# A change to a kernel

A Trainium2 kernel in raw Bass. Each change is traced through the code before it is run; then its result is given, and at the end why.

## The inputs

From the reference program:

~~~python
D_MODEL = 1024
BATCH = 1
SEQ = 256
DEPTH = 2
D_MIX = 2 * D_MODEL
SSD_WIDTH = D_MIX // 2
SSD_HEAD_DIM = 64
SSD_HEADS = SSD_WIDTH // SSD_HEAD_DIM
SSD_GROUPS = 2
SSD_STATE = 64
SSD_CONV = 4
SSD_CHUNK = 128
D_XBC = SSD_WIDTH + 2 * SSD_GROUPS * SSD_STATE
D_SSD_IN = SSD_WIDTH + D_XBC + SSD_HEADS
MLSTM_WIDTH = D_MIX // 4
MLSTM_HEAD_DIM = 128
MLSTM_HEADS = MLSTM_WIDTH // MLSTM_HEAD_DIM
MLSTM_CONV = 4
MLSTM_CHUNK = 128
D_MLSTM_IN = 2 * MLSTM_WIDTH + 2 * MLSTM_HEADS
RWKV_WIDTH = D_MIX // 4
RWKV_HEAD_DIM = 64
RWKV_HEADS = RWKV_WIDTH // RWKV_HEAD_DIM
RWKV_DECAY_RANK = 64
RWKV_AAA_RANK = 64
RWKV_GATE_RANK = 128
D_RWKV_IN = 3 * RWKV_WIDTH + RWKV_DECAY_RANK + RWKV_AAA_RANK + RWKV_GATE_RANK
D_IN = D_SSD_IN + D_MLSTM_IN + D_RWKV_IN
D_FF = 2816
FFN_HALF = 0.5
EPS = 1e-6
RWKV_GN_EPS = 64e-5
_first_inputs = first_inputs
_narrow_inputs = first_inputs
CTX_LEN = 256
GRID_W = 64
N_MIXERS = 2
FFN_DIM = 2816
N_FOURIER_GROUPS = 4
RET_HEADS = 4
N_MOD = 9
def setup_inputs(seed=0):
    out = dict(first_inputs(seed))
    for name, value in second_inputs(seed + 1).items():
        if name != "x":
            out[name + "_2"] = value
    return out
def setup_inputs(seed=0):
    import zlib
    import numpy as np
    out = dict(_drawn_inputs(seed))
    spreads = {}
    factors = {'ctx_2': 7.327,
     'c_ctx_2': 6.366,
     'ada_b_2': 8.0,
     'norm_g_2': 8.0,
     'final_g_2': 7.871,
     'four_b_2': 64.0,
     'ret_decay_2': 7.111}
    for name, (base, spread) in spreads.items():
        noise = np.random.default_rng([zlib.crc32(name.encode()), seed]).standard_normal(out[name].shape)
        drawn = base * np.exp(spread * noise) if base else spread * noise
        out[name] = jnp.asarray(drawn.astype(out[name].dtype))
    for name, factor in factors.items():
        out[name] = (out[name] * factor).astype(out[name].dtype)
    return out
~~~

## The kernel

This version passes the check below. Parts that the changes do not touch are left out, as marked.

~~~python
from contextlib import ExitStack
import numpy as np
import concourse.bass as bass
from concourse import mybir
F32 = mybir.dt.float32
F32R = mybir.dt.float32r
ALU = mybir.AluOpType
ACT = mybir.ActivationFunctionType
AX = mybir.AxisListType.X
P = 128
DECAY = float(np.exp(-0.5))
COLS1 = [("n1", 8), ("nm", 8), ("n2", 8), ("cw", 56), ("cb", 14), ("sn", 8), ("mn", 4), ("mu", 14),
         ("w0", 4), ("a0", 4), ("kk", 4), ("ka", 4), ("rk", 4), ("lw", 4), ("lb", 4)]
NCOL1 = sum(n for _, n in COLS1)
NCOLS = 2 * NCOL1 + 2 * 24 + 2 * 72 + 32
MASKS = ["ident", "tri", "ones", "negT", "neg", "bones", "l2", "l2t", "l4", "l8", "l16", "l32", "l64", "i2"]
RAW = 8
# ... lines 18 to 23 stand in the diff
        self.sem, self.n, self.at, self.counting = sem, 0, {}, True
class Part:
    def __init__(self, line, who):
        self.line, self.who = line, who
    def mark(self, *key):
        line = self.line
        line.n += 1
        if line.counting:
            line.at[(self.who, *key)] = line.at[(self.who, "end")] = line.n
        return line.sem, 1
    def __getitem__(self, key):
        key = (self.who, *key) if isinstance(key, tuple) else (self.who, key)
        return self.line.sem, self.line.at.get(key, 1) if self.line.counting else self.line.at[key]
    def ran(self):
        return (self.who, "end") in self.line.at
class Loads:
    def __init__(self, sem, count=1):
        self.sem, self.all = sem, (sem, 16 * count)
    def mark(self):
        return self.sem, 16
class Counting:
    def matmul(self, *a, **k):
        return self
    transpose = activation = tensor_tensor = tensor_scalar = scalar_tensor_tensor = tensor_copy = matmul
    tensor_reduce = reciprocal = memset = tensor_tensor_scan = dma_start = then_inc = matmul
class Engine:
    def __init__(self, eng, chained):
        self.eng, self.chained, self.seen, self.before = eng or Counting(), chained, {}, None
        self.counting = eng is None
    def wait_ge(self, sem, n):
        if n > self.seen.get(sem.name, 0):
            self.seen[sem.name] = n
            if not self.counting:
                self.eng.wait_ge(sem, n)
    def __call__(self):
        if self.chained and self.before:
            self.wait_ge(*self.before)
        return self.eng
    def mark(self, part, *key):
        inc = part.mark(*key)
        self.before = part.line.sem, part.line.n
        return inc
def mm(p, o, l, r, start=True, stop=True):
    return p().matmul(o, l, r, start=start, stop=stop, skip_group_check=True)
def mm3(p, o, wh, wl, xh, xl, start, stop):
    mm(p, o, wh, xh, start, False)
    mm(p, o, wh, xl, False, False)
    return mm(p, o, wl, xh, False, stop)
def bc(a, n):
    return a.unsqueeze(1).broadcast_to([a.shape[0], n, a.shape[1]])
def bl(a, n):
    return a.unsqueeze(2).broadcast_to([a.shape[0], a.shape[1], n])
def v256(b):
    return b[:, :].rearrange("p (a b) -> p a b", b=256)
def v128(b):
    return b[:, :].rearrange("p (a b) -> p a b", b=128)
def v64(b):
    return b[:, :].rearrange("p (a b) -> p a b", b=64)
def half(c):
    return slice((c % 2) * 256, (c % 2) * 256 + 256)
class Map:
    def __init__(self, nc, at, over=""):
        self.nc, self.at, self.name = nc, at, over
    def take(self, name, *shape, dt=F32):
        t = self.nc.alloc_sbuf_tensor_at(self.name + name, [P, *shape], dt, offset=self.at)
        self.at += (4 * int(np.prod(shape)) + 31) // 32 * 32
        assert self.at <= END
        return t[tuple(ALL for _ in range(len(shape) + 1))]
    def over(self, name):
        return Map(self.nc, self.at, self.name + name)
    def split(self, name, *shape):
        return self.take(name + "_h", *shape, dt=F32R), self.take(name + "_l", *shape, dt=F32R)
class Core:
    def __init__(self, nc, A, ctx):
        self.nc, self.A, self.ctx = nc, A, ctx
        self.lines, self.stages, self.order, self.opening = {}, {}, [], {}
        m = Map(nc, (nc.sbuf_base + LINE - 1) // LINE * LINE)
        at = [m.at + 8192 * i for i in range(5)] + [END - 8192 * (2 + i) for i in range(RAW - 5)]
        m.at = at[4] + 8192
        self.raw = [Map(nc, at[i]).take(f"raw{i}", 2048) for i in range(RAW)]
        self.far = at[3]
        self.lo = [Map(nc, at[i]).take(f"lo{i}", 2048, dt=F32R) for i in range(RAW)]
        self.hi = [m.take(f"hi{i}", 2048, dt=F32R) for i in range(2)]
        self.xt = m.take("xt", 2, 1024)
        self.msk = m.take("msk", len(MASKS), 128)
        self.mask2 = m.take("mask2", 2, 128)
        self.scanm = m.take("scanm", 256)
        self.cols = m.take("cols", NCOLS)
        self.rows = m.take("rows", 120)
        self.mods = m.take("mods", 2, 72, 2)
        self.gcol = m.take("gcol", 3, 2, 8)
        self.growt = m.take("grow", 128)
        self.st = m.take("st", 512)
        self.silb = m.take("silb", 2, 1024)
# ... lines 118 to 124 stand in the diff
        self.lvl = [self.msk[:, 8 + i, :] for i in range(5)]
        self.i2 = self.msk[:, 13, 0:64]
        self.onesrow = self.msk[0:1, 2, :]
        c2 = 2 * NCOL1
        self.ng2 = self.cols[:, c2:c2 + 48].rearrange("p (l j c) -> p l j c", l=2, j=3)
        self.ab2 = self.cols[:, c2 + 48:c2 + 192].rearrange("p (l c) -> p l c", l=2)
        self.heads = self.cols[:, c2 + 192:c2 + 224].rearrange("p (c h) -> p c h", h=8)
        self.sct = self.st[:, 256:272].rearrange("p (c v) -> p c v", v=2)
        self.xa = [self.xt[:, t, :] for t in range(2)]
        self.ring = [Loads(self.sem(f"ring{i}")) for i in range(RAW)]
        self.wac, self.wdv = Part(self.line("w", "hi"), 0), Part(self.line("w", "lo"), 0)
    def sem(self, name):
        return self.ctx.enter_context(self.nc.semaphore("s_" + name))
    def line(self, kind, engine):
        key = f"{kind}_{engine}"
        if key not in self.lines:
            self.lines[key] = Line(self.sem(key))
        return self.lines[key]
    def at(self, offset, name, *shape):
        return Map(self.nc, self.free + offset).take(name, *shape)
    def split(self, offset, name, *shape):
        return Map(self.nc, self.free + offset).split(name, *shape)
    def area(self, his=2):
        return Map(self.nc, self.free + (8192 if his == 3 else 0))
    def col(self, l, name, i=0, n=1):
        at = l * NCOL1
        for nm, w in COLS1:
            if nm == name:
                break
            at += w
        return self.cols[:, at + i:at + i + n]
    def plan(self):
        phase, used, turn, count = {}, [], {}, [0] * RAW
        self.tiles, self.weights, self.phase = [], [], []
        places = 5
        for pos, name in enumerate(self.order):
            s = self.stages[name]
            ph = phase.get(name, 0)
            phase[name] = ph + 1
            self.phase.append(ph)
            places = s.places or places
            for src, width in s.tiles.get(ph, ()):
                n = len(s.mine)
                s.mine.append(len(self.weights) if s.his else len(self.tiles))
                if s.his:
                    self.weights.append((s, n, len(self.tiles), width, pos))
                i = min(range(s.near if n < s.near < 5 else places), key=lambda i: turn.get(i, -1))
                count[i] += 1
                self.tiles.append((src, width, s, n, i, count[i], turn.get(i)))
                turn[i] = len(self.tiles) - 1
            used.append(len(self.weights))
        for name, s in self.stages.items():
            assert phase.get(name, 0) == s.phases, (name, phase.get(name), s.phases)
        self.hislot, last = [], {}
        self.early, self.late = [[] for _ in self.order], [[] for _ in self.order]
        ends = {}
        for pos, name in enumerate(self.order):
            ends[name, self.phase[pos]] = pos
        first = 0
        for w, (s, n, r, width, pos) in enumerate(self.weights):
            if n == 0 and s.spare is not None:
                self.hi.append(s.spare)
                self.hislot.append((len(self.hi) - 1, None))
                self.early[next(i for i, n in enumerate(used) if n + 4 > w)].append(w)
                continue
            else:
                his = s.his_first if n == 0 and s.his_first else s.his
                h, ahead = min(range(his), key=lambda i: last.get(i, -1)), his - 1
                before = last.get(h)
                last[h] = w
                if n in s.hold:
                    first = max(first, ends[s.key, s.hold[n]])
            self.hislot.append((h, before))
# ... lines 198 to 200 left out
            if before is not None:
# ... lines 202 to 208 left out
                if free == first:
                    self.late[first].append(w)
                    continue
            assert first <= pos
            self.early[first].append(w)
# ... lines 214 to 220 left out
    def high(self, w):
        return self.hi[self.hislot[w][0]][:, 0:self.weights[w][3]]
# ... lines 223 to 229 left out
        before = self.hislot[w][1]
# ... lines 231 to 240 left out
        for src, width, s, _, i, _, before in self.tiles:
# ... lines 242 to 252 left out
    def run(self, name, e, split=None):
        going = {}
        for pos, which in enumerate(self.order):
# ... lines 256 to 258 left out
            for w in self.early[pos] if split else ():
                split(e, w)
            next(going[which], None)
            for w in self.late[pos] if split else ():
                split(e, w)
class Stage:
    phases, his, places, since, tail, spare, his_first, near, hold = 1, 0, 0, (), 1, None, 0, 5, {}
    def __init__(self, K, kind, who, after=()):
        self.K, self.after, self.tiles, self.mine, self.last_of = K, after, {}, [], {}
# ... lines 268 to 283 left out
class Setup(Stage):
# ... lines 285 to 290 left out
        K, A = self.K, self.K.A
# ... lines 292 to 301 left out
        K, A = self.K, self.K.A
# ... lines 303 to 311 left out
    def vector(self, v):
        v().memset(self.K.st[:, 500:501], -0.5).then_inc(*v.mark(self.dv, "half"))
# ... lines 314 to 317 left out
    def gpsimd(self, g):
        g.wait_ge(*self.dv["half"])
# ... lines 320 to 334 left out
        K = self.K
# ... lines 336 to 350 left out
class Norm(Stage):
    idle = None
    def __init__(self, K, who, before, rows, hs, xs, o, scale, bias=None, mod=None, turn=None):
        super().__init__(K, "norm", who)
        self.before, self.rows, self.hs, self.scale, self.bias, self.mod = before, rows, hs, scale, bias, mod
        self.xs, self.o = xs, o
# ... lines 357 to 363 left out
        at = 2 * (j % 4) if len(self.rows) == 2 else 2 + 2 * (j % 3)
# ... lines 365 to 371 left out
    def tensor(self, p):
        K = self.K
# ... lines 374 to 379 left out
        p.wait_ge(*self.dv["xs", self.turn[-1]])
        for j, pair in enumerate(self.pairs):
            for m, (c, s) in enumerate(pair):
# ... lines 383 to 385 left out
                for t in range(2):
                    p.wait_ge(*(self.dv if c < 4 else self.ac)["xs", 2 * s + t])
                    x = p().transpose(b[:, t * 128:(t + 1) * 128], self.xs[:, 2 * s + t, c * 128:(c + 1) * 128], K.ident)
                x.then_inc(*p.mark(self.pe, "tr", j, m))
        yield
    def scalar(self, a):
        halves = [slice(0, 512), slice(512, 1024)]
        for i, t in enumerate(self.turn):
            for h, c in enumerate(halves):
                for s in self.before:
                    s.row(a, t, h)
                a().activation(self.xs[:, t, c], self.rows[t][:, c], ACT.Square, scale=1.0 / 32,
# ... lines 398 to 404 left out
        for j, pair in enumerate(self.pairs):
# ... lines 406 to 416 left out
            a().activation(self.hs[0][self.part(j)], self.out(j), ACT.Copy).then_inc(*a.mark(self.ac, "hi", j))
        yield
    def scaled_act(self, a, t):
        a.wait_ge(*self.po["r", t])
        a().activation(self.xs[:, t, 512:1024], self.rows[t][:, 512:1024], ACT.Copy,
                       scale=self.r[:, t:t + 1]).then_inc(*a.mark(self.ac, "xs", t))
    def scaled_dve(self, v, t):
        v.wait_ge(*self.po["r", t])
        v().tensor_scalar(self.xs[:, t, 0:512], self.rows[t][:, 0:512], self.r[:, t:t + 1], None,
                          ALU.mult).then_inc(*v.mark(self.dv, "xs", t))
# ... lines 427 to 451 left out
        K, at = self.K, 8 * (3 * j + 1)
# ... lines 453 to 455 left out
    def low(self, v, j):
        v.wait_ge(*self.ac["hi", j])
        v().tensor_tensor(self.hs[1][self.part(j)], self.out(j), self.hs[0][self.part(j)].bitcast(F32),
# ... lines 459 to 466 left out
class GateRows(Stage):
    phases = 2
    def __init__(self, K, l, after, bank):
        super().__init__(K, "grow", f"grow{l}", [after])
        self.l, self.bank = l, bank
        self.rows = K.nc.dram_tensor(f"grows{l}", (48, 128), F32, kind="Internal").ap()
        self.out = Loads(K.sem(f"grows{l}"))
    def vector(self, v):
        K = self.K
# ... lines 476 to 490 left out
        K = self.K
# ... lines 492 to 511 left out
class Gated:
    def __init__(self, gates, rows, rot):
        self.gates, self.rows, self.rot = gates, rows, rot
    def vector(self, v, s, k, t, h, bank):
        c = slice(h * 512, (h + 1) * 512)
        o = self.rot[:, h, :]
        self.gates.done(v)
        v().tensor_tensor(o, bank[:, :], self.gates.gb[:, t // 2, c], ALU.mult).then_inc(*v.mark(s.dv, "out", k, t, h))
# ... lines 520 to 523 left out
class Half:
    gates = None
# ... lines 526 to 536 left out
class Ffn(Stage):
    def __init__(self, K, who, norm, finish, gu, down, parts, nt, rot, hf):
        super().__init__(K, "ffn", who)
        self.norm, self.finish, self.parts, self.nt = norm, finish, parts, nt
        self.his, self.places = (3, 8) if nt == 2 else (2, 7)
        self.rot, self.hf, self.tail, self.loads = rot, hf, nt, ()
        ph, j, n = 0, 0, 0
        self.groups, self.hold = [], {}
        for k, count in enumerate(parts):
# ... lines 546 to 553 left out
            self.groups.append(groups)
# ... lines 555 to 565 left out
        at = 4 * (k % 2) + 2 * (j % 2)
# ... lines 567 to 573 left out
    def tensor(self, p):
        K, nt, N, hs, hf = self.K, self.nt, 128 * self.nt, self.norm.hs, self.hf
        self.enter(p)
        n, J = 0, 0
        for k, count in enumerate(self.parts):
            for j in range(count):
# ... lines 580 to 586 left out
                for h, o in enumerate(self.pair(k, J)):
                    for c in range(8):
                        if J == 0:
                            self.norm.ready(p, c)
                        x = mm3(p, o, wh[:, c, h, :], wl[:, c, h, :], hs[0][:, c, 0:N], hs[1][:, c, 0:N], c == 0, c == 7)
# ... lines 592 to 596 left out
            if k == 0 and self.finish.gates:
                p.wait_ge(*self.finish.gates.rows.ac["row"])
            for group in self.groups[k]:
# ... lines 600 to 605 left out
                for at, ((i, chunk), t) in enumerate(order):
# ... lines 607 to 612 left out
                    for h in range(2):
                        c = slice(h * 512, (h + 1) * 512)
                        x = mm3(p, self.back(k, t, h)[:, :], hf[0][:, j, rows], hf[1][:, j, rows], wh[:, c], wl[:, c],
# ... lines 616 to 627 left out
    def scalar(self, a):
        N = 128 * self.nt
# ... lines 630 to 633 left out
        for k, count in enumerate(self.parts):
            for j in range(count):
                s = self.rot[:, J % 3, :]
# ... lines 637 to 644 left out
                a().activation(self.hf[0][:, j, 0:N], s, ACT.Copy).then_inc(*a.mark(self.ac, "hi", J))
# ... lines 646 to 654 left out
    def vector(self, v):
        N = 128 * self.nt
        self.enter(v)
        J = 0
        for k, count in enumerate(self.parts):
            for j in range(count):
                s = self.rot[:, J % 3, :]
# ... lines 662 to 664 left out
                v.wait_ge(*self.ac["hi", J])
                v().tensor_tensor(self.hf[1][:, j, 0:N], s, self.hf[0][:, j, 0:N].bitcast(F32),
# ... lines 667 to 678 left out
class RowNorm(Stage):
    phases = 2
    def __init__(self, K, who, before, gain, junk, src, result=None, ctx=None):
        super().__init__(K, "rows", who)
        self.before, self.gain, self.junk, self.src, self.result, self.ctx = before, gain, junk, src, result, ctx
# ... lines 684 to 692 left out
    def scalar(self, a):
        K = self.K
        for t in range(2):
            for h in range(2):
# ... lines 697 to 699 left out
                a().activation(self.junk[:, t, c], K.xa[t][:, c], ACT.Square, scale=1.0 / 32,
# ... lines 701 to 708 left out
    def vector(self, v):
        K = self.K
        v.wait_ge(*self.loaded.all)
        for t in range(2):
# ... lines 713 to 717 left out
            for h in range(2):
                c = slice(512 * h, 512 * h + 512)
                v().scalar_tensor_tensor(out=K.xa[t][:, c], in0=K.xa[t][:, c], scalar=r, in1=self.gain[:, c], op0=ALU.mult,
                                         op1=ALU.mult).then_inc(*v.mark(self.dv, "x", t, h))
            yield
    def store(self, sp):
        o = self.result.rearrange("o (t p) d -> t p (o d)", p=P)
        for t in range(2):
            for h in range(2):
                c = slice(512 * h, 512 * h + 512)
                sp.wait_ge(*self.dv["x", t, h])
                sp().dma_start(o[t][:, c], self.K.xa[t][:, c]).then_inc(*self.stored.mark())
        sp.wait_ge(*self.stored.all)
class Mixer:
    def __init__(self, K, l):
# ... lines 733 to 738 left out
        self.hx = m.split(who + "hx", 8, 256)
        self.gl = m.take(who + "gl", 256)
        assert m.at == K.free + ROWS
        far = Map(K.nc, K.far)
# ... lines 743 to 746 left out
        self.ys = out.split("ys", 16, 256)
# ... lines 748 to 764 left out
        self.S = scan.take("S", 4, 4, 64)
        self.SA, self.Yb, self.Yc = (scan.take(n, 16, 64) for n in ("SA", "Yb", "Yc"))
        self.Xt = Map(K.nc, first).take(who + "Xt", 2, 1024)
        self.zt = Map(K.nc, first + 8192).take(who + "zt", 2, 1024)
        self.sw = Map(K.nc, first + 16384).take(who + "sw", 3, 4, 128)
        self.ot = Map(K.nc, first + 24576).take(who + "ot", 2, 512)
        rest = Map(K.nc, first + 28672).over(who + "rest")
# ... lines 772 to 780 left out
        xt, zt = (Map(K.nc, first + i).split(who + f"ys{i}", 4, 256) for i in (0, 8192))
        rows = [(self.hx[0], self.hx[1], 4), (*xt, 0), (*zt, 0), (self.hx[0], self.hx[1], 0)]
        self.yc = [[part[:, first4 + j, :] for part in (hi, lo)] for hi, lo, first4 in rows for j in range(4)]
# ... lines 784 to 797 left out
        self.l, self.M, self.norm = l, M, norm
# ... lines 799 to 810 left out
        A, l, small = self.K.A, self.l, self.M.small
# ... lines 812 to 816 left out
        K = self.K
# ... lines 818 to 829 left out
        K, us = self.K, self.M.us
# ... lines 831 to 841 left out
class Prep(Stage):
# ... lines 843 to 852 left out
    def tensor(self, p):
        K, M, ps = self.K, self.M, self.K.ps
        t1, A, D = M.t[1], self.ac, self.dv
# ... lines 856 to 858 left out
        for j, name in enumerate(("w", "a")):
            rows = slice(64 * j, 64 * j + 64)
            for c in range(4):
                mm(p, ps[2 * j + c // 2][:, half(c)], M.small[rows, c * 128:(c + 1) * 128],
# ... lines 863 to 872 left out
        for c in range(4):
            mm(p, ps[c // 2][:, half(c)], M.spread[0:8, c, :], M.t[2][0:8, 0, :]).then_inc(*p.mark(self.pe, "rn", c))
# ... lines 875 to 877 left out
        for c in range(4):
            mm(p, ps[2 + c // 2][:, half(c)], K.bones, M.t[3][:, c, :]).then_inc(*p.mark(self.pe, "rk", c))
# ... lines 880 to 905 left out
    def scalar(self, a):
        K, M, l, ps = self.K, self.M, self.l, self.K.ps
# ... lines 908 to 914 left out
        for c in range(4):
            a.wait_ge(*self.pe["w", c | 1])
            a().activation(M.sgw[:, c, :], ps[c // 2][:, half(c)], ACT.Sigmoid,
                           bias=K.col(l, "w0", c)).then_inc(*a.mark(self.ac, "w", c))
        yield
        for c in range(4):
            a.wait_ge(*self.pe["a", c | 1])
            a().activation(M.ab[:, c, :], ps[2 + c // 2][:, half(c)], ACT.Sigmoid,
# ... lines 923 to 943 left out
        K, M, l, ps = self.K, self.M, self.l, self.K.ps
# ... lines 945 to 1002 left out
class Inv(Stage):
# ... lines 1004 to 1007 left out
    def tensor(self, p):
        K, M, ps = self.K, self.M, self.K.ps
        E, D, A, G = self.pe, self.dv, self.ac, self.po
        self.enter(p)
        for T in range(2):
# ... lines 1013 to 1073 left out
            for i in range(2):
# ... lines 1075 to 1079 left out
                for h in range(8):
                    c, j = divmod(h, 2)
                    hs, os = slice(h * 64, (h + 1) * 64), slice(64 * j, 64 * j + 64)
                    mm(p, b[os, c * 128:c * 128 + 64], M.nT[rs, T * 8 + h, 0:64], M.bet[rs, T, hs])
                    mm(p, b[os, c * 128 + 64:c * 128 + 128], M.cht[rs, T, hs], M.vt[rs, T, hs], True, False)
                    x = mm(p, b[os, c * 128 + 64:c * 128 + 128], M.bet[rs, T, hs], M.nT[rs, T * 8 + h, 64:128],
# ... lines 1086 to 1089 left out
        K, M, ps = self.K, self.M, self.K.ps
# ... lines 1091 to 1114 left out
        K, M, ps, D = self.K, self.M, self.K.ps, self.dv
# ... lines 1116 to 1164 left out
        K, M, G = self.K, self.M, self.po
# ... lines 1166 to 1196 left out
        K, M, ps, E, D = self.K, self.M, self.K.ps, self.pe, self.dv
        S = M.S
# ... lines 1199 to 1281 left out
        K, M, l, ps, E, D = self.K, self.M, self.l, self.K.ps, self.pe, self.dv
        S = M.S
# ... lines 1284 to 1330 left out
        self.M, self.norm, self.prep = M, norm, prep
# ... lines 1332 to 1339 left out
        K, M, E, hx = self.K, self.M, self.pe, self.M.hx
# ... lines 1341 to 1383 left out
class RestOut(Stage):
    phases = 25
    def __init__(self, K, l, M, rest, inv):
        super().__init__(K, "rout", f"rout{l}")
# ... lines 1388 to 1390 left out
        K, M, E = self.K, self.M, self.rest.pe
# ... lines 1392 to 1426 left out
    def columns(self, c):
        return self.rest.bank(c // 2)[:, half(c)] if c < 10 else self.M.xm[:, c - 10, :]
    def vector(self, v):
        K, M, D = self.K, self.M, self.dv
# ... lines 1431 to 1452 left out
        v().tensor_scalar(M.nA, M.nA, -1.0, None, ALU.mult).then_inc(*v.mark(D, "A"))
# ... lines 1454 to 1457 left out
class Turned(Stage):
# ... lines 1459 to 1466 left out
    def turn_act(self, a, first, count, banks, name):
        for c in range(count):
            a.wait_ge(*self.pe["back", c // 2])
            a().activation(self.M.yc[first + c][0], self.K.ps[banks[c // 2]][:, half(c)], ACT.Copy,
                           scale=self.K.col(self.l, name, c)).then_inc(*a.mark(self.ac, "hi", c))
    def turn_dve(self, v, first, count, banks, name):
        for c in range(count):
            hi, lo = self.M.yc[first + c]
            v.wait_ge(*self.ac["hi", c | 1])
            v().scalar_tensor_tensor(out=lo, in0=self.K.ps[banks[c // 2]][:, half(c)], scalar=self.K.col(self.l, name, c),
                                     in1=hi.bitcast(F32), op0=ALU.mult, op1=ALU.subtract).then_inc(*v.mark(self.dv, "lo", c))
class Ssd(Turned):
# ... lines 1479 to 1488 left out
        K, M, ps, E, D, A = self.K, self.M, self.K.ps, self.pe, self.dv, self.ac
# ... lines 1490 to 1569 left out
    def scalar(self, a):
        K, M, ps, E, D, A = self.K, self.M, self.K.ps, self.pe, self.dv, self.ac
        self.enter(a)
        for n in range(4):
# ... lines 1574 to 1576 left out
            if n == 1:
                a.wait_ge(*D["en"])
                a().activation(self.wd, self.en, ACT.Exp).then_inc(*a.mark(A, "wd"))
                a().activation(self.xa1, self.acu[:, 16:32], ACT.Exp).then_inc(*a.mark(A, "xa"))
# ... lines 1581 to 1610 left out
        K, M, ps, E, D, A = self.K, self.M, self.K.ps, self.pe, self.dv, self.ac
# ... lines 1612 to 1659 left out
        K, M, T, g, q = self.K, self.M, n // 4, n // 2 % 2, n % 2
# ... lines 1661 to 1669 left out
    def add_across(self, v, g):
        M = self.M
        tmp, x = M.xw[:, g * 512:(g + 1) * 512], M.Xt[:, 1, g * 512:(g + 1) * 512]
        v.wait_ge(*self.ac["xa"])
# ... lines 1674 to 1679 left out
        K, M = self.K, self.M
# ... lines 1681 to 1714 left out
        K, M, ps, E, D, A = self.K, self.M, self.K.ps, self.pe, self.dv, self.ac
# ... lines 1716 to 1801 left out
        K, M, ps, E, D, A = self.K, self.M, self.K.ps, self.pe, self.dv, self.ac
# ... lines 1803 to 1866 left out
        K, M, ps, E, D, A = self.K, self.M, self.K.ps, self.pe, self.dv, self.ac
# ... lines 1868 to 1948 left out
class MixOut(Stage):
# ... lines 1950 to 1954 left out
        self.which = [6, 7, 0, 1, 2, 3, 4, 5]
# ... lines 1956 to 1966 left out
        K = self.K
# ... lines 1968 to 1992 left out
    def vector(self, v):
        self.enter(v)
        for i in range(4):
            hi, lo = self.M.yc[12 + i]
            v.wait_ge(*self.ac["ys", i])
            key = ("ys",) if i == 3 else ("ys", i)
            v().tensor_tensor(lo, self.M.yT[:, 12 + i, :], hi.bitcast(F32), ALU.subtract).then_inc(*v.mark(self.dv, *key))
# ... lines 2000 to 2022 left out
        K, ys = self.K, self.ys
# ... lines 2024 to 2076 left out
class Fourier(Stage):
    his, phases, places, tail = 2, 15, 7, 4
    def __init__(self, K, who, before, l, rows, finish):
        super().__init__(K, "four", who)
        self.before, self.l, self.rows, self.finish = before, l, rows, finish
        self.Z, self.fs = K.at(0, "fZ", 2, 4, 257), K.split(16384, "fs", 8, 512)
        self.wx, self.d2, self.mid = K.at(67584, "fwx", 1024), K.at(63488, "fd2", 2, 512), K.at(71680, "fmid", 256)
        self.wxs = [Map(K.nc, K.free + at).take(f"fwx{at}", 1024, dt=F32R) for at in (12288, 67584)]
        self.hT, self.rot, self.d1 = K.at(72704, "fhT", 8, 256), K.at(80896, "frot", 2, 512), K.at(84992, "fd1", 2, 257)
        self.sines, self.fx = K.at(87104, "fsin", 2, 256), K.split(98304, "fx", 512)
        self.xs = [K.at(0, "fxs0", 2, 1024), K.at(90112, "fxs", 2, 1024)]
# ... lines 2088 to 2100 left out
    def tensor(self, p):
        K, E = self.K, self.pe
        yield
        for s in range(2):
            for i in range(21):
# ... lines 2106 to 2111 left out
                if i < 8:
                    for t in range(2):
                        p.wait_ge(*(self.dv if i < 4 else self.ac)["xs", s, t])
                        x = p().transpose(b[:, t * 128:(t + 1) * 128], self.xs[s][:, t, i * 128:(i + 1) * 128], K.ident)
# ... lines 2116 to 2121 left out
                else:
                    g = i - 16
                    p.wait_ge(*self.second.all)
                    for h in range(2 if g < 4 else 1):
                        for m in range(2):
                            if g < 4:
                                self.emptied(p, 21 * s + 8 + 4 * m + g)
                                z, o = self.Z[:, m, g, h * 128:(h + 1) * 128], b[:, half(h)]
                            else:
                                z, o = self.Z[:, m, :, 256], b[0:4, 0:256]
                            x = mm(p, o, z, self.d2[:, m, half(h)], m == 0, m == 1)
# ... lines 2133 to 2159 left out
    def scalar(self, a):
        K, E, A, l = self.K, self.pe, self.ac, self.l
# ... lines 2162 to 2165 left out
        for s in range(2):
            for i in range(21):
# ... lines 2168 to 2180 left out
                elif i >= 16:
# ... lines 2182 to 2188 left out
                    if g:
                        a.wait_ge(*self.dv["e", n - 1])
                        a().activation(self.fs[0][:, 2 * g - 2:2 * g, half(s)], self.rot[:, (g - 1) % 2, :].rearrange(
                            "p (a b) -> p a b", a=2), ACT.Copy).then_inc(*a.mark(A, "hi", s, g - 1))
                    if g == 4:
                        a.wait_ge(*self.dv["e", n])
                        a().activation(self.fx[0][0:5, half(s)], self.mid[0:5, :], ACT.Copy).then_inc(*a.mark(A, "hi", s, 4))
# ... lines 2196 to 2207 left out
    def squares(self, a, s):
        for t in range(2):
            for h in range(2):
                c = slice(512 * h, 512 * h + 512)
                self.before.row(a, 2 * s + t, h)
                a().activation(self.xs[s][:, t, c], self.rows[2 * s + t][:, c], ACT.Square, scale=1.0 / 32,
                               accum_out=self.ms[:, t, h:h + 1]).then_inc(*a.mark(self.ac, "sq", s, t, h))
    def norm_act(self, a, s):
        for t in range(2):
            a.wait_ge(*self.po["r", s, t])
            a().activation(self.xs[s][:, t, 512:1024], self.rows[2 * s + t][:, 512:1024], ACT.Copy,
                           scale=self.r[:, t:t + 1]).then_inc(*a.mark(self.ac, "xs", s, t))
    def vector(self, v):
        K, E, D, l = self.K, self.pe, self.dv, self.l
# ... lines 2222 to 2226 left out
        for s in range(2):
            for i in range(21):
                n = 21 * s + i
                if self.mine_dve(n):
# ... lines 2231 to 2237 left out
                    elif i < 20:
                        g = i - 16
                        u, sines, o = self.bank(n)[:, 0:256], self.sines[:, g % 2, :], self.rot[:, g % 2, :]
# ... lines 2241 to 2245 left out
                    else:
# ... lines 2247 to 2250 left out
                        v.wait_ge(*self.ac["hi", s, 4])
                        fx = (slice(0, 5), half(s))
# ... lines 2253 to 2271 left out
    def low(self, v, s, g):
        fs = (ALL, slice(2 * g, 2 * g + 2), half(s))
        v.wait_ge(*self.ac["hi", s, g])
        v().tensor_tensor(self.fs[1][fs], self.rot[:, g % 2, :].rearrange("p (a b) -> p a b", a=2),
                          self.fs[0][fs].bitcast(F32), ALU.subtract).then_inc(*v.mark(self.dv, "lo", s, g))
    def norm_dve(self, v, s):
# ... lines 2278 to 2281 left out
        for t in range(2):
            v.wait_ge(*self.po["r", s, t])
            v().tensor_scalar(self.xs[s][:, t, 0:512], self.rows[2 * s + t][:, 0:512], self.r[:, t:t + 1], None,
                              ALU.mult).then_inc(*v.mark(self.dv, "xs", s, t))
# ... lines 2286 to 2297 left out
class Ret(Stage):
# ... lines 2299 to 2301 left out
        self.norm, self.yT = norm, yT
        self.cs = K.area().take("rcs", 2, 256)
        self.far, self.which = m.take("rfar", 2, 4, 256), m.take("rwhich", 2, 2, 256)
# ... lines 2305 to 2316 left out
    def project(self, p, h, kh):
        K, hs = self.K, self.norm.hs
        wh, wl = (w.rearrange("p (k n) -> p k n", k=4) for w in self.ready(p, 6 * h + kh))
        for m in range(2):
            for k in range(4):
# ... lines 2322 to 2324 left out
                mm3(p, K.ps[0][:, m * 256:(m + 1) * 256], wh[:, k, n0:n0 + 128], wl[:, k, n0:n0 + 128],
                    hs[0][:, kk, 0:256], hs[1][:, kk, 0:256], kk == 0 and m == 0, kk == 7)
        for m in range(2):
            if h == 0:
                self.norm.ready(p, 7 if m or kh else 3)
            for k in range(4):
                n0, kk = 256 + m * 128, 4 * kh + k
                x = mm3(p, K.ps[1 + m][:, :], wh[:, k, n0:n0 + 128], wl[:, k, n0:n0 + 128], hs[0][:, kk, :],
                        hs[1][:, kk, :], kk == 0, kk == 7)
        x.then_inc(*p.mark(self.pe, "tile", 6 * h + kh))
    def halves(self, p, h, kh, first, banks):
        K, hs, D, A, n = self.K, self.norm.hs, self.dv, self.ac, 6 * h + first + kh
        wh, wl = (w.rearrange("p (k n) -> p k n", k=4) for w in self.ready(p, n))
        for t, b in enumerate(banks):
# ... lines 2339 to 2345 left out
            for k in range(4):
                kk = 4 * kh + k
                x = mm3(p, K.ps[b][:, :], hs[0][:, kk, c], hs[1][:, kk, c], wh[:, k, :], wl[:, k, :], kk == 0, kk == 7)
        x.then_inc(*p.mark(self.pe, "tile", n))
    def tensor(self, p):
        K, ps, E, D, A = self.K, self.K.ps, self.pe, self.dv, self.ac
# ... lines 2352 to 2354 left out
        for h in range(4):
# ... lines 2356 to 2360 left out
            for tj in range(4):
                keys, c = self.qr[:, 1] if tj < 2 else self.qk[:, 2], slice(tj % 2 * 128, tj % 2 * 128 + 128)
                for m in range(2):
                    x = mm(p, ps[tj // 2][:, half(tj)], keys[:, m, c], self.qr[:, 0, m, :], m == 0, m == 1)
# ... lines 2365 to 2394 left out
        K, ps, E, D, A, C = self.K, self.K.ps, self.pe, self.dv, self.ac, self.K.A
# ... lines 2396 to 2436 left out
        K, ps, E, D, A = self.K, self.K.ps, self.pe, self.dv, self.ac
# ... lines 2438 to 2465 left out
                v.wait_ge(*E["y", h, t])
                v().tensor_copy(y[:, t, :], ps[5 + t][:, :]).then_inc(*v.mark(D, "y", h, t))
            v().tensor_reduce(self.mu, y, AX, ALU.add).then_inc(*v.mark(D, "sum", h))
            v().tensor_scalar(self.mu, self.mu, 1.0 / 512, None, ALU.mult).then_inc(*v.mark(D, "mu", h))
            for t in range(2):
                v().tensor_scalar(y[:, t, :], y[:, t, :], self.mu[:, t:t + 1], None,
                                  ALU.subtract).then_inc(*v.mark(D, "yc", h, t))
            yield
            v.wait_ge(*self.po["r", h])
            for t in range(2):
                v.wait_ge(*A["g", h, t])
                v().scalar_tensor_tensor(out=y[:, t, :], in0=y[:, t, :], scalar=self.va[:, t:t + 1], in1=self.g[:, t, :],
                                         op0=ALU.mult, op1=ALU.mult).then_inc(*v.mark(D, "yn", h, t))
            yield
            yield
    def gpsimd(self, g):
        va = self.va
        self.enter(g)
        yield
        yield
        for h in range(4):
            for _ in range(4):
                yield
            g.wait_ge(*self.ac["sq", h, 1])
            g().tensor_scalar(va, va, 1.0 / 512, 1e-6, ALU.mult, ALU.add).then_inc(*g.mark(self.po, "ms", h))
            g().tensor_tensor(va, va, self.K.st[:, 500:501].broadcast_to([P, 2]), ALU.pow).then_inc(*g.mark(self.po, "r", h))
            yield
            yield
def network(K):
    A, order, stages = K.A, K.order, K.stages
    filled, rows_of = [0], []
    def put(name, stage):
        stages[name], stage.key = stage, name
        return stage
    def run(s):
        order.append(s.key)
    def fill(n=1):
        for _ in range(n):
            if filled[0] < Ada.phases:
                filled[0] += 1
                run(K.ada)
    def fill_to(tiles):
        while filled[0] < min(4 * tiles, Ada.phases):
            fill()
    def ffn(s, gates=(), late=0):
        gates = list(gates)
        for k, count in enumerate(s.parts):
            for j in range(count):
                run(s)
                if s.nt == 4:
                    fill(4)
                elif filled[0] or j > 3:
                    fill()
                if gates and j >= late:
                    run(gates.pop(0))
            for g in s.groups[k]:
                if len(g) == 1:
                    for _ in range(s.nt if g == s.groups[k][-1] else 1):
                        run(s)
                    if s.nt == 2:
                        fill(2)
    def join(s, *norms):
        norm = norms[-1]
        for t in range(s.tail):
            run(s)
            if len(norms) > 1:
                if t:
                    run(norm)
                run(norms[0])
            elif s.tail < 4 or t:
                run(norm)
        if s.tail == 4 or len(norms) > 1:
            run(norm)
# ... lines 2539 to 2549 stand in the diff
            for _ in range(3):
                run(norm)
            run(setup)
        else:
            join(before, norm)
        if (l, which) != (1, 2):
            ffn(s)
        return s
    def mixers(l, before):
        M = Mixer(K, l)
        norm = put(f"mn{l}", Norm(K, f"mn{l}", [before], K.xa, M.hx, K.at(ROWS, f"mn{l}xs", 2, 1024),
                                  K.at(ROWS + 8192, f"mn{l}no", 3, 512), lambda c, s: K.col(l, "nm", c)))
        norm.idle = 0, 14
        prw = put(f"prw{l}", ProjRw(K, l, M, norm))
        prep = put(f"prep{l}", Prep(K, l, M, prw))
        inv = put(f"inv{l}", Inv(K, l, M, prep))
        scan = put(f"scan{l}", Scan(K, l, M, inv))
        rest = put(f"rest{l}", Rest(K, l, M, norm, prep))
        ev = put(f"rout{l}", RestOut(K, l, M, rest, inv))
        ssd = put(f"ssd{l}", Ssd(K, l, M, scan, ev))
        ml = put(f"ml{l}", Mlstm(K, l, M, scan, ev, ssd))
        out = put(f"out{l}", MixOut(K, f"out{l}", M, rest, scan, ssd, ml, A["w_out"][l], Whole(K.xa)))
        def beside(s, *counts):
            for n in counts:
                run(s)
                for i in range(n):
                    run(rest)
        def conv(n=1):
            for _ in range(n):
                run(ev)
        join(before, norm)
        for _ in range(prw.phases):
            run(prw)
        for i in range(4):
            run(rest)
        beside(prep, 0, 4, 6, 6, 2, 4, 2, 0)
        beside(inv, 1, 1)
        conv()
        beside(inv, 1, 1)
        conv()
        beside(inv, 1, 2)
        conv()
        beside(inv, 1, 2)
        conv()
        beside(inv, 1, 1)
        conv()
        beside(inv, 1, 1)
        conv()
        beside(inv, 1, 2)
        conv()
        beside(inv, 2, 1)
        conv()
        beside(inv, 1, 1)
        for i in range(2):
            beside(inv, 1)
            conv()
            beside(inv, 1)
        beside(inv, 1, 1, 1)
        conv()
        beside(inv, 2, 2)
        conv()
        beside(inv, 3)
        beside(scan, 4)
        conv()
        beside(scan, 4)
        conv(2)
        beside(scan, 6)
        conv(7)
        beside(scan, 3, 3, 4, 4)
        conv()
        for i in range(10):
            run(rest)
        beside(scan, 10)
        conv(2)
        for s in "osmsmsmsmsmsmsmsmsmsmsmsmsmsmsmsmomomomomoo":
            run({"s": ssd, "m": ml, "o": out}[s])
        return out, [ssd, ml]
    def half_ffn(l, j, nt, parts, rows, before, xs, o, hs, gb, rot, fin, hf, spare, turn=None):
        name, N = f"half{l}{j}", 128 * nt
        gb = K.at(gb, name + "gb", nt // 2, 1024)
        hs = [Map(K.nc, K.free + at).take(f"{name}hs{i}", 8, N, dt=F32R) for i, at in enumerate(hs)]
        hf = [Map(K.nc, K.free + at).take(f"{name}hf{i}", max(parts), N, dt=F32R) for i, at in enumerate(hf)]
        norm = put(name + "n", Norm(K, name + "n", [before], rows[:nt], hs, K.at(xs, name + "xs", nt, 1024),
                                    K.at(o, name + "no", 3, 512), lambda c, v: K.sct[:, c, v:v + 1],
                                    lambda c, v: K.mods[:, l, 24 * j + c, v:v + 1], (l, j), turn))
        if j == 0:
            rows_of.append(put(f"grow{l}", GateRows(K, l, norm, 6)))
        gates = put(name + "g", Gates(K, name + "g", [norm], rows_of[l], j, nt // 2, gb))
        s = put(name, Ffn(K, name, norm, Gated(gates, rows, K.at(fin, name + "fin", 2, 512)), A["ffn_gu_2"][l, j // 2],
                          A["ffn_w_down_2"][l, j // 2], parts, nt, K.at(rot, name + "rot", 3, N), hf))
        if spare:
            s.spare = Map(K.nc, K.free + spare).take(name + "hi", 2048, dt=F32R)
        return norm, [rows_of[l]] * (0 if j else 2) + [gates], s
    setup = put("set", Setup(K))
    K.setup, K.ada = setup, put("ada", Ada(K, setup))
    run(setup)
    K.opening = {0: 3, 1: 4}
    ct = Map(K.nc, K.end - 8192).take("ct", 2, 1024)
    both = K.xa + [ct[:, t, :] for t in range(2)]
    s = setup
    for l in range(2):
        s = first(l, 1, s)
        s = first(l, 2, *mixers(l, s))
    rows1 = put("rows1", RowNorm(K, "rows1", [s], K.at(89088, "fn", 1024), K.at(ROWS, "junk1", 2, 1024), A["final_norm"],
                                 None, ct))
    s.loads = [rows1]
    norm, gates, half = half_ffn(0, 0, 4, [11, 11], both, rows1, ROWS, ROWS + 16384, (0, 72704), 16384, 93184, 89088,
                                 (ROWS, 50176), 16384, [2, 3, 0, 1])
    norm.idle = 0, 30
    ffn(s, [norm, norm], late=8)
    fill_to(36)
    join(s, rows1, norm)
    ffn(half, gates)
    gb, rot = K.at(49152, "four_gb", 2, 1024), K.at(59392, "four_fin", 2, 512)
    gates = put("fourgates", Gates(K, "fourg", [half], rows_of[0], 1, 2, gb))
    four = put("four", Fourier(K, "four", half, 0, both, Gated(gates, both, rot)))
    for s in (half, half, four, half, half, four, gates, four, four, four, four, four, four):
        run(s)
    for _ in range(3):
        run(four)
    norm, gates, half = half_ffn(0, 2, 4, [11, 11], both, four, 0, 16384, (45056, 61440), 90112, 77824, 83968, (0, 22528),
                                 90112)
    norm.idle = 0, 17
    join(four, norm)
    ffn(half, gates)
    fill_to(72)
    before = half
    norm, gates, half = half_ffn(1, 0, 4, [11, 11], both, before, 45056, 61440, (0, 16384), 90112, 32768, 38912,
                                 (45056, 67584), 69632)
    norm.idle = 0, 22
    join(before, norm)
    ffn(half, gates)
    yT, hs = K.at(8192, "retyT", 16, 256), K.split(24576, "reths", 8, 512)
    m = Map(K.nc, K.free + 57344)
    norm = put("retn", Norm(K, "retn", [half], both, hs, K.at(8192, "retxs", 4, 1024), K.at(57344, "retno", 3, 512),
                            lambda c, v: K.sct[:, c, v:v + 1], lambda c, v: K.mods[:, 1, 24 + c, v:v + 1], (1, 1)))
    ret = put("ret", Ret(K, "ret", norm, yT, ct, m))
    ret.spare = K.area().take("rethi", 2048, dt=F32R)
    assert m.at <= K.end - 2 * 8192, (m.at, K.end - 2 * 8192)
    ys = K.split(24576, "ys", 16, 256)
    gb, rot = K.at(57344, "retgb", 1, 1024), K.at(63488, "retfin", 2, 512)
    gates = put("retgates", Gates(K, "retg", [ret], rows_of[1], 1, 1, gb))
    rout = put("retout", Out(K, "retout", [ret], A["ret_w_out_2"][0], yT, ys, Gated(gates, K.xa, rot), 6))
    norm.idle = 0, 22
    join(half, norm)
    for _ in range(ret.phases):
        run(ret)
    for q in range(rout.phases - rout.tail):
# ... lines 2698 to 2704 stand in the diff
    join(rout, norm)
    ffn(half, gates)
    K.final = put("rows2", RowNorm(K, "rows2", [half], K.at(83968, "fg", 1024), K.at(53248, "junk2", 2, 1024), A["final_g_2"],
                                   K.out))
    half.loads = [K.final]
    for _ in range(half.tail):
        run(half)
        run(K.final)
def build(nc, A, out):
    with ExitStack() as ctx:
        K = Core(nc, A, ctx)
        K.out = out
        network(K)
        K.plan()
        for name in ("pe", "ac", "dv", "po"):
            program(K, name, None)
        K.start_over()
        block = ctx.enter_context(nc.Block())
        @block.sync
        def _(eng):
            sp = Engine(eng, False)
            K.setup.sync(sp)
            K.fetch(sp)
            K.final.store(sp)
        @block.tensor
        def _(eng):
            program(K, "pe", eng)
        @block.scalar
        def _(eng):
            program(K, "ac", eng)
        @block.vector
        def _(eng):
            program(K, "dv", eng)
        @block.gpsimd
        def _(eng):
            program(K, "po", eng)
def program(K, name, eng):
    e = Engine(eng, name != "pe")
    K.run(name, e, {"ac": K.split_hi, "dv": K.split_lo}.get(name))
def constants():
    f = np.float32
    i = np.arange(128)
    a, b = np.meshgrid(i, i, indexing="ij")
    ch = a // 64 == b // 64
    def level(n):
        h = n // 2
        return ((a // n == b // n) & (a % n < h) & (b % n >= h)).astype(f)
    m = dict(ident=np.eye(128), tri=a <= b, ones=np.ones((128, 128)), negT=np.where(a <= b, 0, -1e30),
             neg=np.where(b <= a, 0, -1e30), bones=ch, l2=level(2).T, l2t=level(2), l4=level(4), l8=level(8),
             l16=level(16), l32=level(32), l64=level(64), i2=np.hstack([np.eye(128)[:, :64] + np.eye(128)[:, 64:]] * 2))
    c = {"c_msk": np.stack([np.asarray(m[n], f) for n in MASKS], 1)}
    strict, incl = (ch & (a < b)).astype(f), (ch & (a <= b)).astype(f)
    c["c_mask2"] = np.stack([strict, incl], 1)
    c["c_scan"] = np.broadcast_to((np.arange(256) % 64 != 0).astype(f), (128, 256)).copy()
    n = np.arange(256)
    ang = 2 * np.pi * ((n[:, None] * n[None, :]) % 256) / 256
    C, S = np.cos(ang), np.sin(ang)
    d1 = np.concatenate([C[:, :128], S[:, :128], C[:, 128:129]], 1).astype(f)
    d2 = (np.concatenate([C, S], 1) / 256).astype(f)
    c["c_dft1"] = d1.reshape(2, 128, 257).transpose(1, 0, 2).copy()
    c["c_dft2"] = d2.reshape(2, 128, 512).transpose(1, 0, 2).copy()
    inv = (f(10000.0) ** (-np.arange(64, dtype=f) / f(64))).astype(f)
    row, colm = (n // 64).astype(f), (n % 64).astype(f)
    g = np.concatenate([row[:, None] * inv, colm[:, None] * inv], 1).astype(f)
    c["c_rope"] = np.stack([np.cos(g).T, np.sin(g).T], 1).astype(f)
    dif = n[None, :] - n[:, None]
    t = np.stack([np.concatenate([np.maximum(dif, 0), 256 + dif]), np.concatenate([np.maximum(-dif, 0), 256 - dif])])
    c["c_far"] = t.astype(f).reshape(2, 4, 128, 256).transpose(2, 0, 1, 3).copy()
    t = np.stack([dif >= 0, dif <= 0]).astype(f)
    c["c_which"] = t.reshape(2, 2, 128, 256).transpose(2, 0, 1, 3).copy()
    return c
def layout(x):
    col = lambda a: np.ascontiguousarray(a).reshape(-1, 128).T
    d = {}
    def tiles(w, n):
        m = w.shape[1] // n
        return np.ascontiguousarray(w.reshape(8, 128, m, n).transpose(2, 1, 0, 3)).reshape(m, 128, 8 * n)
    def gate_up(g, u):
        w = np.stack([g.reshape(8, 128, 22, 128), u.reshape(8, 128, 22, 128)])
        return np.ascontiguousarray(w.transpose(3, 2, 1, 0, 4)).reshape(22, 128, 2048)
# ... lines 2785 to 2809 left out
    for n in ("x", "mlstm_wq", "mlstm_wk", "mlstm_wv", "rwkv_w_up", "rwkv_a_up", "rwkv_g_up", "w_out", "ctx_2",
              "final_norm", "final_g_2", "ret_w_out_2"):
# ... lines 2812 to 2840 left out
    arrays, A = {}, {}
# ... lines 2842 to 2844 left out
        A[name] = nc.dram_tensor("in_" + name, a.shape, mybir.dt.from_np(a.dtype), kind="ExternalInput").ap()
# ... lines 2846 to 2849 left out
~~~

## The check

Each version is built for the chip and then run in the instruction-level simulator with its race detector on. The run must end, and the outputs must be finite and agree with the reference within bounds. A version can fail by a data race, a semaphore race, a deadlock, NaN or inf, wrong values, a read of memory that it has not written, or a refusal by the build. The simulator fills memory that was never written with NaN and refuses most reads of bytes that still belong to an earlier tile. The race detector takes semaphore waits and drains, with what follows from them, as order. Queue order serves between TensorE's matmuls and transposes, except in the row-tile case below; on another engine it does not order a compute instruction's write after an earlier compute instruction's read, whatever the distance. It also counts as data races, when nothing orders them, two engines on one PSUM bank and 32-partition quadrant, reads included; two matmuls from different row tiles of one tiling mode into one bank and quadrant; and two Pool instructions in which different Q7 cores both read or both write the same 16 partitions, the cores being counted from each operand's start partition. A wait on an engine's compute instruction covers its earlier compute instructions. Most reads of SBUF or PSUM bytes last written under another tensor's name are refused, padding included.

## Change 1, to the kernel above

~~~diff
--- before.py
+++ after.py
@@ -18,6 +18,7 @@
 ROWS = 27648
 END = 229248
 LINE = 128
+STEP = 64
 ALL = slice(None)
 class Line:
     def __init__(self, sem):
@@ -118,7 +119,7 @@
         self.prod = m.take("prod", 1024)
         m.at = (m.at + LINE) // 256 * 256 + LINE
         self.free, self.end = m.at, END
-        self.hi.append(Map(nc, m.at).take("hi2", 2048, dt=F32R))
+        self.hi.append(Map(nc, m.at + STEP).take("hi2", 2048, dt=F32R))
         self.ps = [ctx.enter_context(nc.psum_tensor(f"ps{i}", [P, 512], F32)) for i in range(8)]
         (self.ident, self.tri, self.ones, self.negT, self.neg, self.bones, self.l2,
          self.l2t) = (self.msk[:, i, :] for i in range(8))
@@ -2539,11 +2540,11 @@
         run(norm)
     def first(l, which, before, since=()):
         name, gain = f"f{which}{l}", "n1" if which == 1 else "n2"
-        norm = put(name + "n", Norm(K, name + "n", [before], K.xa, K.split(8192, name + "hs", 8, 256),
-                                    K.at(ROWS, name + "xs", 2, 1024), K.at(ROWS + 8192, name + "no", 3, 512),
+        norm = put(name + "n", Norm(K, name + "n", [before], K.xa, K.split(8192 + STEP, name + "hs", 8, 256),
+                                    K.at(ROWS + STEP, name + "xs", 2, 1024), K.at(ROWS + 8192 + STEP, name + "no", 3, 512),
                                     lambda c, s: K.col(l, gain, c)))
         s = put(name, Ffn(K, name, norm, Half(K.xa), A[f"ffn{which}_w_gate_up"][l], A[f"ffn{which}_w_down"][l], [22], 2,
-                          K.at(8192 + 16384, name + "rot", 3, 256), K.split(ROWS + 16384, name + "hf", 22, 256)))
+                          K.at(8192 + 16384 + STEP, name + "rot", 3, 256), K.split(ROWS + 16384, name + "hf", 22, 256)))
         s.since = since
         norm.idle = None if before is setup else (0, 15) if which == 1 else (4, 15)
         if before is setup:
@@ -2698,7 +2699,8 @@
         run(rout)
         if q < 1:
             run(gates)
-    norm, gates, half = half_ffn(1, 2, 2, [22], K.xa, rout, 8192, 16384, (53248, 61440), 69632, 79872, 75776, (8192, 30720),
+    norm, gates, half = half_ffn(1, 2, 2, [22], K.xa, rout, 8192 + STEP, 16384 + STEP, (53248 + STEP, 61440 + STEP), 69632 + STEP,
+                                 79872, 75776, (8192 + 256, 30720 + 256),
                                  None)
     half.since = [ret]
     norm.idle = 0, 21
~~~

### Trace

1. The hunks in order:
 - `STEP = 64` is new.
 - `hi2` moves from `m.at` to `m.at + STEP`.
 - In `first`, `hs`, `xs`, `no` and `rot` move by 64, while `hf` stays at `ROWS + 16384`.
 - In `half_ffn(1, 2, 2, ...)`, xs, o, hs and gb move by 64. hf moves by 256, while rot 79872 and fin 75776 stay.
 - No semaphore, PSUM bank or shape changes. Offsets below are from `K.free`.

2. `hi2` holds 2048 fp32 words, 8192 bytes, so it covers 64..8256. It is used where `his` is 3, such as an `Ffn` with `nt == 2`. In `first`, hs is 8256..16448 and 16448..24640, and rot (3*256*4 = 3072) is 24640..27712. xs is 27712..35904, no is 35904..42048, and hf is 44032..66560 and 66560..89088. These ranges are disjoint, and `hi2` stops exactly where hs begins.

3. `junk1` sits unmoved at ROWS = 27648, so it covers the last 64 bytes of rot, slot 2. Can the ACT Square reach them while they are live? Slot 2 is last used at J = 20. Its low half goes through `v().tensor_tensor(self.hf[1][:, j, 0:N], s, ...)`, and the down matmuls need that result. A finished row needs all 22 chunks, so rot is dead before `rows1` writes. This overlap is harmless.

4. `half12` has 22 chunks of 256 fp32 words, 1024 bytes each. hf[0] is 8448..30976 and hf[1] is 30976..53504. hs[0] is 53312..61504, hs[1] is 61504..69696, gb is 69696..73792, fin is 75776..79872 and rot is 79872..82944. The last 192 bytes of hf[1] therefore lie on hs[0]. The old hf[1] ended at 53248, exactly where hs[0] began.

5. Does that overlap corrupt hs[0]? The shared bytes are columns 208..255 of hf[1] chunk 21. DVE writes chunk 21 after `v.wait_ge(*self.ac["hi", J])` with J = 21. The ACT copy takes `s`, the gated product of the gate and up banks for J = 21. Those banks come from `mm3(... hs[0][:, c, 0:N] ...)`, the last reads of hs because `parts` is `[22]`. The data chain places this write after them, so hs[0] is safe.

6. hf[0] covers xs (8256..16448) and o (16448..22592), as it did before the shift. Chunk values depend on the normalised hs, which consumes xs and o first. Chunk 0 is produced only after J = 0 has read every c, so all of hs exists by then.

7. What follows on the tail of hf[1]? `K.final` uses `K.at(53248, "junk2", 2, 1024)`, covering 53248..61440, and it is unmoved. It now shares 53248..53504 with hf[1]. Chunk 21 starts at 30976 + 21*1024 = 52480, so the shared part is columns 192..255. These belong to row block t = 1 (columns 128..255).

8. Timing: the end of `network` runs `half` then `K.final`, for each of `half.tail` = 2 trips. The down projection is `mm3(p, self.back(k, t, h)[:, :], hf[0][:, j, rows], hf[1][:, j, rows], ...)`. `ffn` leaves the last group to these `s.nt` trips, one for each t. Trip t = 0 finishes row block 0. ACT then executes `a().activation(self.junk[:, t, c], K.xa[t][:, c], ACT.Square, ...)` with t = 0, h = 0, writing 53248..55296. It needs only row block 0. PE's t = 1 matmuls on chunk 21 read hf[1] columns 128..255, bytes 52992..53504, after its t = 0 matmuls.

9. Does any wait order the two? Finishing row 0 covers PE instructions up to the t = 0 result, while the t = 1 reads come later in the PE queue. Neither `Gated.vector` for t = 0 nor the ACT row handling has cause to wait for t = 1, although lines 600-612 and 697-699, with the exact order and waits, are left out. Engines run independently and are ordered only by semaphores, as the Trainium skill's architecture page ("The Big Picture") says. PE read and ACT write on 53248..53504 stay unordered. If ACT were early enough, PE would read bytes written as `junk2`.

10. Other neighbours: `hi2` now reaches 8256 and could touch `retyT` at 8192 if `Out` has `his` of 3, but its class is left out and nothing rests on it. Each start is still a multiple of 32, and fp32 alignment holds. The top of SBUF is untouched.

11. The hs[0] and rot overlaps close through data dependence. The `junk2` overlap with live t = 1 columns of hf[1] does not close, and it is an ordering fault on any schedule. The forecast is a data race in the final normalisation, with a foreign-name read as the less likely first report.

Verdict before the run: it fails with a data race (chance of passing: 7 in 100).

### Result

The version failed with a data race.

~~~text
RaceCondition: Single-core race (core 0)
WRITE(junk2_319) without proper synchronization with prior op READ(half12hf1_313) which is PE instruction #17236, but this WRITE is only synchronized with PE instructions through #17212.
Prior Instruction I-19567 :  PE Matmult out=[dt.float32@ps6_set:[[512, 128], [1, 512]]] in=[dt.float32r@hi0_65_set+1024:[[2048, 128], [1, 512]], dt.float32r@half12hf1_313_set+5504:[[5632, 128], [1, 128]]] start_tensor_calc=False stop_tensor_calc=True tile_size=(128, 128) tile_position=(0, 0)  update:S[s_ffn_pe]++1
Current Instruction I-23878 : ACT Activation wait:S[s_w_hi]>=361 out=[dt.float32@junk2_319_set:[[2048, 128], [1, 512]], dt.float32@st_76_set+12:[[512, 128], [1, 1]]] in=[dt.float32@xt_67_set:[[2048, 128], [1, 512]], 0, 0.03125, 0] func=ActivationFunctionType.Square  update:S[s_rows_act]++1
~~~

## Trying a fix

Steps 7 to 9 found it. half12hf1+5504 is chunk 21 at t = 1, bytes 52992..53504; junk2_319 starts at 53248, and its write is synchronized only through PE #17212, short of read #17236. The `8192 + 256, 30720 + 256` shift needs junk2 moved 256 too; step 3 clears junk1.

~~~diff
--- before.py
+++ after.py
@@ -2707,5 +2707,5 @@
     join(rout, norm)
     ffn(half, gates)
-    K.final = put("rows2", RowNorm(K, "rows2", [half], K.at(83968, "fg", 1024), K.at(53248, "junk2", 2, 1024), A["final_g_2"],
+    K.final = put("rows2", RowNorm(K, "rows2", [half], K.at(83968, "fg", 1024), K.at(53248 + 256, "junk2", 2, 1024), A["final_g_2"],
                                    K.out))
     half.loads = [K.final]
~~~

junk2 becomes 53504..61696 and begins where hf[1] ends, so no live hf column is overwritten. It now covers 192 bytes of hs[1] besides hs[0], but both are last read for J = 21, before any finished row. gb, fin, rot and fg lie higher. The remaining risk is a late fault hidden behind this one; the earlier overlaps, including `hi2` beside `retyT`, ran before the stop without a report. Chance of passing: 93 in 100.

The patched version passed the check.

The run confirms that moving `junk2` to 53504 cures the fault and that the overlaps left in place pass; the patched version was not run on a chip. No order is added. It gives up no part of the change, but `junk2` now also covers the first 192 bytes of hs[1]. Putting only hf back at its old offsets would not do: hf[0] would start at 8192, while `hi2`, which `half12` uses because its `nt` is 2, now reaches 8256.

## Why change 1 failed

The deciding rule is the check's: a compute instruction's write must be ordered after another engine's earlier read of the same bytes, by semaphore waits or drains and what follows from them. Before the change, disjoint addresses protected these lines, since hf[1] ended exactly where `junk2` began.

A chip would be exposed too (not run). The Trainium skill's "The Big Picture" says that engines run in parallel, synchronise only through semaphores, and that unsynced access to the same memory is a real hazard. An early Square would put squares into low parts that the t = 1 matmuls still read.

The trace in hindsight. The forecast was right, and steps 7 to 9 reached the real cause. The message settles the doubt in step 9, which rested partly on left-out lines, as it said.

One statement of step 6 is wrong: "hf[0] covers xs (8256..16448)". hf[0] starts at 8448, so it covers only 8448..16448 of xs. The conclusion there is unaffected.

The other new overlaps that the trace names remain in the patched version, which passed: the 192 bytes of hf[1] on hs[0] from step 4, `junk1` on rot (27648..27712), and the reach of `hi2` to 8256, over `retyT` at 8192. The trace does not name other tensors that start at ROWS and cover the same 64 bytes of a rot in `first`, such as the `mn{l}xs` of `mixers` and `half00xs`. Like `junk1`, these two are written on those 64 bytes only from finished rows of the `Ffn` before them, by when its rot is dead.

To carry over. When buffers at hand-set offsets are shifted, recompute the end of each against the start of every unshifted neighbour, including scratch that a later stage places there. Where a new overlap appears, ask whether the later stage starts after only part of the earlier one's reads, as `RowNorm` does here after row block 0.
